# A change to a kernel

A Trainium2 kernel in Tile for eight cores. Each change is traced through the code before it is run; then its result is given, and at the end why.

## The inputs

From the reference program:

~~~python
D_MODEL = 1024
BATCH = 1
SEQ = 256
DEPTH = 1
DEC_BATCH = 1
DEC_SEQ = 1024
PAST_LEN = 128
N_ATTN_HEADS = 8
N_KV_HEADS = 2
ATTN_HEAD_DIM = 64
WINDOW = 128
ATTN_BLOCK = 128
ROPE_THETA = 10000.0
N_GLA_HEADS = 4
GLA_KEY_DIM = 64
GLA_VALUE_DIM = 128
GLA_GATE_RANK = 16
GLA_GATE_NORMALIZER = 16.0
GLA_CHUNK = 64
D_FF = 2816
EPS = 1e-6
ATTN_Q = N_ATTN_HEADS * ATTN_HEAD_DIM
ATTN_KV = N_KV_HEADS * ATTN_HEAD_DIM
GLA_QK = N_GLA_HEADS * GLA_KEY_DIM
GLA_V = N_GLA_HEADS * GLA_VALUE_DIM
MIX_WIDTH = ATTN_Q + GLA_V
IN_SPLIT_OFFSETS = [ATTN_Q, ATTN_Q + ATTN_KV, ATTN_Q + 2 * ATTN_KV, ATTN_Q + 2 * ATTN_KV + GLA_QK, ATTN_Q + 2 * ATTN_KV + 2 * GLA_QK, ATTN_Q + 2 * ATTN_KV + 2 * GLA_QK + GLA_V, ATTN_Q + 2 * ATTN_KV + 2 * GLA_QK + 2 * GLA_V, ATTN_Q + 2 * ATTN_KV + 2 * GLA_QK + 2 * GLA_V + GLA_GATE_RANK]
IN_PROJ_WIDTH = ATTN_Q + 2 * ATTN_KV + 2 * GLA_QK + 2 * GLA_V + 2 * GLA_GATE_RANK
kernel_name = 'hymba_swa_gla_macaron_encoder'
def setup_float32(seed: int = 0) -> dict:
    key = jax.random.key(0)
    ks = jax.random.split(key, 24)
    f32 = jnp.float32
    def w(k, shape, fan_in):
        return jax.random.normal(k, shape, f32) * (fan_in ** -0.5)
    def gain(k, shape):
        return 1.0 + 0.01 * jax.random.normal(k, shape, f32)
    return {
        'x_prompt': jax.random.normal(ks[0], (BATCH, SEQ, D_MODEL), f32),
        'x_sample': jax.random.normal(ks[1], (DEC_BATCH, DEC_SEQ, D_MODEL), f32),
        'norm_ffn1': gain(ks[2], (DEPTH, D_MODEL)),
        'w_ffn1_gate': w(ks[3], (DEPTH, D_MODEL, D_FF), D_MODEL),
        'w_ffn1_up': w(ks[4], (DEPTH, D_MODEL, D_FF), D_MODEL),
        'w_ffn1_down': w(ks[5], (DEPTH, D_FF, D_MODEL), D_FF),
        'norm_mix': gain(ks[6], (DEPTH, D_MODEL)),
        'w_in': w(ks[7], (DEPTH, D_MODEL, IN_PROJ_WIDTH), D_MODEL),
        'attn_sink': 0.5 * jax.random.normal(ks[8], (DEPTH, N_ATTN_HEADS), f32),
        'w_gla_decay_fwd': w(ks[9], (DEPTH, GLA_GATE_RANK, GLA_QK), GLA_GATE_RANK),
        'b_gla_decay_fwd': 0.1 * jax.random.normal(ks[10], (DEPTH, GLA_QK), f32),
        'w_gla_decay_bwd': w(ks[11], (DEPTH, GLA_GATE_RANK, GLA_QK), GLA_GATE_RANK),
        'b_gla_decay_bwd': 0.1 * jax.random.normal(ks[12], (DEPTH, GLA_QK), f32),
        'gla_out_norm': gain(ks[13], (DEPTH, GLA_VALUE_DIM)),
        'w_out': w(ks[14], (DEPTH, MIX_WIDTH, D_MODEL), MIX_WIDTH),
        'norm_ffn2': gain(ks[15], (DEPTH, D_MODEL)),
        'w_ffn2_gate': w(ks[16], (DEPTH, D_MODEL, D_FF), D_MODEL),
        'w_ffn2_up': w(ks[17], (DEPTH, D_MODEL, D_FF), D_MODEL),
        'w_ffn2_down': w(ks[18], (DEPTH, D_FF, D_MODEL), D_FF),
        'norm_final': gain(ks[19], (D_MODEL,)),
    }
def setup_float32(seed=0):
    import zlib
    import numpy as np
    out = dict(_drawn_inputs(seed))
    spreads = {}
    factors = {'norm_ffn1': 8.0,
     'norm_mix': 6.739,
     'attn_sink': 8.0,
     'b_gla_decay_fwd': 4.622,
     'b_gla_decay_bwd': 4.784,
     'gla_out_norm': 8.0,
     'norm_ffn2': 8.0,
     'norm_final': 5.676}
    for name, (base, spread) in spreads.items():
        noise = np.random.default_rng([zlib.crc32(name.encode()), seed]).standard_normal(out[name].shape)
        drawn = base * np.exp(spread * noise) if base else spread * noise
        out[name] = __import__('jax').numpy.asarray(drawn.astype(out[name].dtype))
    for name, factor in factors.items():
        out[name] = (out[name] * factor).astype(out[name].dtype)
    return out
def setup_inputs():
    return {k: jnp.asarray(v).astype(jnp.bfloat16) for k, v in setup_float32(0).items()}
~~~

## The kernel

This version passes the check below. Parts that the changes do not touch are left out, as marked.

~~~python
from contextlib import ExitStack
import numpy as np
import ml_dtypes
from concourse import bass, mybir
from concourse.libnrt import (
    PhysicalAddress,
    get_dma_mask_from_physical,
    logical_to_physical_core_id,
)
BF = mybir.dt.bfloat16
F32 = mybir.dt.float32
I32 = mybir.dt.int32
AF = mybir.ActivationFunctionType
OP = mybir.AluOpType
PE = mybir.EngineType.PE
ACT = mybir.EngineType.Activation
SP = mybir.EngineType.SP
POOL = mybir.EngineType.Pool
NT = 320
ARMS = 128
EPS = 1e-6
SUBS = ((128, 192), (0, 128))
BLK = ((0, 128), (128, 128), (256, 64))
# ... lines 24 to 95 left out
NWARM = 24
def kernel(tc, ins, outs):
    nc = tc.nc
    V, S, G, T, D = nc.vector, nc.scalar, nc.gpsimd, nc.tensor, nc.sync
# ... lines 100 to 102 left out
    def arm_peer(arm, lg):
        pp = logical_to_physical_core_id(lg, arm.node_id_4, trn_type="TRN2")
        pa = PhysicalAddress.from_phys(pp)
        mask = get_dma_mask_from_physical(arm.pa.phys, pp)
        return dict(pid=pa.pnc, routing_id=pa.rid, dma_engine_mask=mask)
    def incs(arm, src, dst):
        a = logical_to_physical_core_id(src, arm.node_id_4, trn_type="TRN2")
        b = logical_to_physical_core_id(dst, arm.node_id_4, trn_type="TRN2")
        return bin(get_dma_mask_from_physical(a, b)).count("1")
    with ExitStack() as es:
        sb = es.enter_context(tc.sbuf_pool(name="sb", bufs=1))
        wk = es.enter_context(tc.sbuf_pool(name="wk", bufs=2))
        pg = es.enter_context(tc.psum_pool(name="pg", bufs=2))
        pb = es.enter_context(tc.psum_pool(name="pb", bufs=4))
        def bank(name, dt=F32):
            return pb.tile([128, 512 if dt == F32 else 1024], dt, name=name, tag="b")
        def dbank(name):
            return pg.tile([128, 2, 512], F32, name=name, tag="gu")
# ... lines 121 to 123 left out
        def st(shape, dt, name, tag=None, til=None):
            a, b = ph[0], ph[0] if til is None else til
            size = int(np.prod(shape[1:])) * (4 if dt == F32 else 2)
            size = -(-size // 32) * 32
            if tag in tags:
                off = tags[tag]
            else:
                off = 0
                for o, e in sorted((o, e) for o, e, x, y in placed if x <= b and a <= y):
                    if off + size <= o:
                        break
                    off = max(off, e)
                if tag:
                    tags[tag] = off
            placed.append((off, off + size, a, b))
            return sb.tile(shape, dt, name=name, tag=name, offset=off)
        def wt(shape, dt, name, tag):
            return wk.tile(shape, dt, name=name, tag=tag)
        last_mm = [None]
        def keep(t, n):
            for i in range(n):
                T.matmul(t[:, 1, 320:512], lhsT=ones[:], rhs=xm[:, i % 8, 0:192], start=True, stop=True)
        def keep2(t, n):
            for i in range(n):
                T.matmul(t[:, 1, 384:512], lhsT=ones[:], rhs=ones[:], start=True, stop=True)
        def mm(out, lhsT, rhs, start, stop):
            last_mm[0] = T.matmul(out, lhsT=lhsT, rhs=rhs, start=start, stop=stop)
        def bc(ap, n):
            return ap.unsqueeze(1).to_broadcast([ap.shape[0], n, ap.shape[1]])
# ... lines 153 to 155 left out
        YP = ((0, 512), (512, 384), (896, 128))
        r3e = [st([128, w], BF, f"r3e_{i}", til=9) for i, (_, w) in enumerate(YP)]
        rk = st([128, 3, NT], BF, "rk", til=9)
        rdc = st([128, 3, 4], F32, "rdc", til=9)
# ... lines 160 to 169 left out
        def pair_sends(pairs):
            js = [(sems.pop(), dst, src) for dst, src in pairs]
            for arm in tc.SwitchCoreId([POOL], n=ARMS):
                peer = dict(
                    pid=arm.pa.pnc ^ 1,
                    routing_id=arm.pa.rid,
                    dma_engine_mask=get_dma_mask_from_physical(arm.pa.phys, arm.pa.phys ^ 1),
                )
                for sem, dst, src in js:
                    cc.remote_dma(dst, src, remote_sem=sem, **peer)
            return [lambda sem=sem, dst=dst: cc.wait_inc(sem, 16, acquire=[dst]) for sem, dst, src in js]
        def pair_send(dst, src):
            return pair_sends([(dst, src)])[0]
# ... lines 183 to 190 left out
        def rows8(nm):
            return ins[nm][:].flatten().rearrange("(a b) -> a b", b=128)
# ... lines 193 to 195 left out
        S.dma_start(out=idt[:], in_=tabs["cst"][:, 0:128])
        G.dma_start(out=grow1[:], in_=rows8("norm_ffn1"))
        D.dma_start(out=xp[:], in_=ins["x_prompt"][0, :, :])
        S.dma_start(out=xs[1][:], in_=ins["x_sample"][0, 128:256, :])
        S.preload_act_table_set("natural_log_exp_and_others")
        FC = ((0, 2), (2, 4), (4, 6), (6, 8), (8, 10), (10, 11))
        def make_gu(i, til):
            wg, wu, loads = [], [], []
            for c, (a, b) in enumerate(FC):
                for lst, nm in ((wg, "gate"), (wu, "up")):
                    lst.append(st([128, 8, (b - a) * 128], BF, f"w{i}{nm}{c}", tag=f"w{nm}{c}", til=til))
            for c, (a, b) in enumerate(FC):
                for lst, nm in ((wg, "gate"), (wu, "up")):
                    src = ins[f"w_ffn{i}_{nm}"][0].rearrange("(k p) f -> p k f", p=128)
# ... lines 210 to 212 left out
            def gate(k, f):
                c = [j for j, (a, b) in enumerate(FC) if a <= f < b][0]
                o = (f - FC[c][0]) * 128
                return wg[c][:, k, o : o + 128], wu[c][:, k, o : o + 128]
            return gate, loads
        def make_d(i, til):
            wd = [st([128, 1024], BF, f"w{i}d{k}", til=til) for k in range(11)]
            loads = [(wd[k][:], ins[f"w_ffn{i}_down"][0, k * 128 : k * 128 + 128, :]) for k in range(11)]
            return wd, loads
# ... lines 222 to 227 left out
        one = st([128, 1], F32, "one", til=9)
# ... lines 229 to 244 left out
        WK, WKS, WV, WGQ, WGK, WQ, WGG = 32, 160, 288, 608, 736, 864, 1120
        D.dma_start(out=win[:, :, 0:32], in_=w_in[:, :, 2304:2336])
        D.dma_start(out=win[:, :, 32:96], in_=w_in[:, :, bass.ds(par * 64 + 512, 64)])
        for i, nm in enumerate(("norm_mix", "norm_ffn2", "norm_final")):
            D.dma_start(out=grow[8 * i : 8 * i + 8, :], in_=rows8(nm))
        D.dma_start(out=grow[24:25, :], in_=ins["gla_out_norm"][:, :])
# ... lines 251 to 280 left out
        def pump(n):
            for o, i in late[:n]:
                d = D.dma_start(out=o, in_=i)
                tc.add_manual_dep(
                    d.ins,
                    last_mm[0].ins.name,
                    mybir.DependencyInfo(mybir.DependencyClass.Sync, mybir.DependencyReason.DATA),
                    reason="paced weight load",
                )
            del late[:n]
# ... lines 291 to 297 left out
        def warmup(n):
            for i in range(n):
                T.matmul(warm[:, i % 2, 0:128], lhsT=ones[:], rhs=ones[:], start=True, stop=True)
# ... lines 301 to 325 left out
        def rstat(ss, n, name, scale):
            ln = wt([128, NT], F32, "ln", "t1")
            S.activation(ln[:, 0:n], ss, AF.Ln, bias=eps[:], scale=scale)
            r = st([128, n], F32, name, til=ph[0] + (ph[0] == 3))
            S.activation(r[:], ln[:, 0:n], AF.Exp, scale=-0.5)
            return r
        ph[0] = 1
        h1 = st([128, 11, NT], BF, "h1", til=2)
        def gu1(gu, f, w):
            for k in range(8):
                mm(gu[:, w, 0:NT], gate1(k, f)[w], xg[:, k, :], k == 0, k == 7)
        def act1(gu, f):
            tmp = wt([128, 2, NT], BF, "gutmp", "t1")
            V.tensor_tensor(out=tmp[:], in0=gu[:, :, 0:NT], in1=bc(R1[:], 2), op=OP.mult)
            sl = wt([128, NT], BF, "slt", "t2")
            S.activation(sl[:], tmp[:, 0, :], AF.Silu)
            V.tensor_tensor(out=h1[:, f, :], in0=tmp[:, 1, :], in1=sl[:], op=OP.mult)
# ... lines 343 to 348 left out
        R1 = rstat(ss[:, 0:NT], NT, "R1", 1.0 / 1024)
        S.preload_act_table_set("silu_and_others")
        gu1(g01[0], 0, 1)
        act1(g01[0], 0)
        gu1(g01[1], 1, 1)
        act1(g01[1], 1)
        for f in range(2, 11):
# ... lines 356 to 358 left out
            act1(gu, f)
        S.preload_act_table_set("natural_log_exp_and_others")
        ph[0] = 2
        x1 = st([128, 8, NT], F32, "x1", til=9)
# ... lines 363 to 367 left out
        def down1(dn, m, ks):
            for k in ks:
                mm(dn[:, 0:NT], wd1[k][:, 128 * m : 128 * m + 128], h1[:, k, :], k == 0, k == 10)
                if m in (2, 4) and k == 4:
                    pump(2)
        def down1_out(dn, m):
            S.activation(s1[:, m, :], dn[:, 0:NT], AF.Copy, scale=0.5)
            V.scalar_tensor_tensor(
                out=x1[:, m, :], in0=dn[:, 0:NT], scalar=0.5, in1=xT[:, m, :], op0=OP.mult, op1=OP.add
            )
        def recv1(a, b):
            for m in range(a, b):
                V.tensor_tensor(out=x1[:, m, :], in0=x1[:, m, :], in1=r1[:, m, :], op=OP.add)
                if m not in XA:
                    V.tensor_scalar(out=xm[:, m, :], in0=x1[:, m, :], scalar1=gmix[:, m : m + 1], scalar2=None, op0=OP.mult)
        XA = ()
        def sq1(a, b):
            for m in range(a, b):
                if m in XA:
                    S.activation(xm[:, m, :], x1[:, m, :], AF.Copy, scale=gmix[:, m : m + 1])
                S.activation(xmq[:, m, :], x1[:, m, :], AF.Square)
        PIECES = ((0, 2), (2, 4), (4, 6), (6, 7), (7, 8))
# ... lines 390 to 396 left out
        gpb = bank("gpb")
        for pi, (a, b) in enumerate(PIECES[1:], 1):
            for m in range(a, b):
                dn = bank("dn")
# ... lines 401 to 423 left out
        ORD = ((2, 1, 0), (0, 1, 2))
        C = st([128, 4, 3], F32, "C")
# ... lines 426 to 437 left out
        R = rstat(ss[:, 0:NT], NT, "Rm", 1.0 / 1024)
# ... lines 439 to 445 left out
        def ring(dst, src, half=False):
            sem = sems.pop()
            for arm in tc.SwitchCoreId([POOL], n=ARMS):
                lg = arm.logical
                base, r = lg - lg % 8, lg % 8
                g, p = r // 2, r % 2
                for j in range(3):
                    to = (g + 3 - j) % 4
                    part = (src[:, 0:256] if to > g else src[:, 256:512]) if half else src[:]
                    cc.remote_dma(dst[:, j, :], part, remote_sem=sem, **arm_peer(arm, base + 2 * to + p))
                tot = sum(incs(arm, base + 2 * ((g + j) % 4) + p, lg) for j in (1, 2, 3))
                cc.wait_inc(sem, tot, acquire=[dst[:]])
        ring(rk, kr)
        pump(1)
        nm = st([128, 10], F32, "nm", til=5)
        den = st([128, 10], F32, "den", til=5)
# ... lines 462 to 464 left out
        def kpiece(b, j):
            i = b - 1 + j
            if i < 0:
                return rk[:, 2, 128:256], rv[2][:, 64:128]
            if i > 1:
                return rk[:, 0, 0:128], rv[0][:, 0:64]
            return kr[:, 128 * i : 128 * i + 128], va[:, i, :]
        JO = (0, 2, 1)
        def scores(b, hs):
            us_ = []
            for h in hs:
                e64 = slice(64 * (h % 2), 64 * (h % 2) + 64)
                sp = bank("sp")
                mm(sp[:, 0:256], ident, amask[:, 256 * b : 256 * b + 256], True, False)
                mm(sp[:, 384:385], ident, sinkb[:, h : h + 1], False, False)
                order = [1, 2, 0] if b == 0 else [0, 1, 2]
                for x, j in enumerate(order):
                    mm(
                        sp[:, 128 * JO[j] : 128 * JO[j] + 128], qr[e64, h // 2, 128 * b : 128 * b + 128], kpiece(b, j)[0][e64, :],
                        False, x == 2,
                    )
                us_.append((4 * b + h, sp))
            return us_
        def pscores():
            us_ = []
            for hp in range(2):
                sp = bank("sp")
                mm(sp[:, 64:256], ident, amask[:, 512:704], True, False)
                mm(sp[:, 256:257], ident, sinkb[:, 8 + hp : 9 + hp], False, False)
                for e in range(2):
                    e64 = slice(64 * e, 64 * e + 64)
                    for s in range(4):
                        rhs = kr[e64, 256:320] if s == 0 else rk[e64, s - 1, 256:320]
                        mm(sp[e64, 64 * s : 64 * s + 64], qr[e64, hp, 256:320], rhs, False, s == 3)
                us_.append((8 + hp, sp))
            return us_
        def smax(units, w):
            for u, sp in units:
                V.tensor_reduce(out=nm[:, u : u + 1], in_=sp[:, 0 : w + 1], axis=mybir.AxisListType.X, op=OP.max, negate=True)
        def sexp(units, w):
            ps = []
            for u, sp in units:
                p_ = st([128, 386], BF, f"p_{u}", tag=f"p_{u % 4}{u // 8}", til=5)
                S.activation(p_[:, 0 : w + 1], sp[:, 0 : w + 1], AF.Exp, bias=nm[:, u : u + 1], accum_out=den[:, u : u + 1])
                ps.append((u, p_))
            return ps
        def snorm(ps, eng=V):
            u0, u1 = ps[0][0], ps[-1][0] + 1
            V.reciprocal(rden[:, u0:u1], den[:, u0:u1])
            out = []
            for u, p_ in ps:
                rd = st([128, 128], BF, f"rd_{u}", tag=f"rd_{u % 4}{u // 8}", til=5)
                eng.tensor_scalar(out=rd[:], in0=ident, scalar1=rden[:, u : u + 1], scalar2=None, op0=OP.mult)
                out.append((p_, rd))
            return out
        def probs(b, hs, ps):
            pts = []
            for h, (p_, rd) in zip(hs, ps):
                tp = bank("ptp")
                for j in range(3):
                    mm(tp[:, 128 * j : 128 * j + 128], p_[:, 128 * JO[j] : 128 * JO[j] + 128], rd[:], True, True)
                pt = st([128, 384], BF, f"pt{b}{h}", tag=f"pt{h}", til=5)
                if b == 0 and h % 2:
                    S.copy(out=pt[:], in_=tp[:, 0:384])
                else:
                    V.tensor_copy(out=pt[:], in_=tp[:, 0:384])
                pts.append(pt)
            return pts
        def attend(b, pts, out):
            for h in range(4):
                e, hp = h % 2, h // 2
                for j in range(3):
                    mm(out[64 * e : 64 * e + 64, hp, :], kpiece(b, j)[1], pts[h][:, 128 * j : 128 * j + 128], j == 0, j == 2)
            (V.tensor_copy if b else S.copy)(out=oma[:, :, 128 * b : 128 * b + 128], in_=out)
# ... lines 539 to 552 left out
        def pattend(pts):
            for hp in range(2):
                for e in range(2):
                    for s in range(4):
                        vv = va[0:64, 2, :] if s == 0 else rv[s - 1][0:64, 128:192]
                        mm(
                            oT[64 * e : 64 * e + 64, hp, 256:320], vv, pts[hp][:, 128 * s + 64 * e : 128 * s + 64 * e + 64], s == 0, s == 3
                        )
            V.tensor_copy(out=oma[:, :, 256:320], in_=oT[:, :, 256:320])
        dq = dbank("dq")
        def qproj(j):
            for k in range(8):
                mm(dq[:, j, 0:NT], win[:, k, WQ + 128 * j : WQ + 128 * j + 128], xm[:, k, :], k == 0, k == 7)
        qproj(0)
        pump(1)
        sn = bank("sn")
        for i, (o, n) in enumerate(BLK):
            mm(sn[0:n, i : i + 1], R[0:1, o : o + n], one[0:1, 0:1], True, True)
        z01, z2 = bank("z01"), bank("z2")
        for i, (o, n) in enumerate(BLK):
            dst = z01[:, 256 * i : 256 * i + 256] if i < 2 else z2[0:64, 0:256]
            mm(dst, rT[:, o : o + n], wdec[:], True, True)
        qproj(1)
        pump(1)
        la = st([128, 3, 256], BF, "la")
        zz = ((z01, 0, 128, 512), (z2, 2, 64, 256))
# ... lines 579 to 597 left out
        for j, w in ((0, WGQ), (1, WGK)):
            for k in range(8):
                mm(dg[:, j, 0:NT], win[:, k, w : w + 128], xm[:, k, :], k == 0, k == 7)
            pump(1)
            if j == 0:
                qp = dbank("qp")
# ... lines 604 to 608 left out
        V.tensor_tensor(out=qr[:], in0=qc[:], in1=qs[:], op=OP.add)
        gqk = st([128, 2, NT], BF, "gqk")
        V.tensor_tensor(out=gqk[:], in0=dg[:, :, 0:NT], in1=bc(R[:], 2), op=OP.mult)
        def vblock(i):
            o, n = BLK[i]
            dvi = bank("dvi")
            for k in range(8):
                mm(dvi[0:n, 0:320], xm[:, k, o : o + n], win[:, k, WV : WV + 320], k == 0, k == 7)
            return dvi
        def vout(i, dvi):
            n = BLK[i][1]
            S.activation(gv[0:n, i, :], dvi[0:n, 64:320], AF.Copy, scale=rn[0:n, i : i + 1])
            V.tensor_scalar(out=va[0:n, i, :], in0=dvi[0:n, 0:64], scalar1=rn[0:n, i : i + 1], scalar2=None, op0=OP.mult)
        cb = dbank("cb")
        for i, (o, n) in enumerate(BLK):
            for d in range(2):
                tri = cst[:, 512 + 128 * d : 640 + 128 * d] if i < 2 else cst[0:64, 768 + 64 * d : 832 + 64 * d]
                ext = cst[:, 896:898] if i < 2 else cst[0:64, 898:900]
                lh = la[0:n, i, 128 * d : 128 * d + 128]
                mm(cb[:, d, o : o + n], lh, tri, True, True)
                mm(cb[:, d, 320 + 2 * i : 322 + 2 * i], lh, ext, True, True)
        sc = st([128, 2, 6], F32, "sc")
        S.activation(sc[:], cb[:, :, 320:326], AF.Exp)
        e2 = wt([128, 2, NT], BF, "e2", "t1")
        S.activation(e2[:], cb[:, :, 0:NT], AF.Exp, scale=-1.0)
        e1 = wt([128, 2, NT], BF, "e1", "t1")
        S.activation(e1[:], cb[:, :, 0:NT], AF.Exp, bias=ln8[:])
        dv0 = vblock(0)
        pump(1)
        vout(0, dv0)
        dt_ = st([128, 2, 3], F32, "dt")
        scv = sc[:].rearrange("p d (a b) -> p d a b", b=2)
        V.tensor_tensor(out=dt_[:], in0=scv[:, :, :, 0], in1=scv[:, :, :, 1], op=OP.mult)
        sdc = st([128, 4], F32, "sdc")
        gsd = sdc[:].rearrange("p (a b) -> p a b", b=2)
        V.tensor_tensor(out=gsd[:, :, 0:1], in0=dt_[:, :, 0:1], in1=dt_[:, :, 1:2], op=OP.mult)
        V.tensor_copy(out=gsd[:, :, 1:2], in_=dt_[:, :, 2:3])
        ring(rdc, sdc)
        ke = st([128, 2, NT], BF, "ke")
        V.tensor_tensor(out=ke[:], in0=bc(gqk[:, 1, :], 2), in1=e2[:], op=OP.mult)
        dsc = st([128, 8, 128], BF, "dsc")
        scf = st([128, 2], F32, "scf")
        for d in range(2):
            V.tensor_tensor(out=scf[:, d : d + 1], in0=sc[:, d, 2 * d + 1 - d : 2 * d + 2 - d], in1=dt_[:, d, 1 - d : 2 - d], op=OP.mult)
        for i in range(3):
            for d in range(2):
                (G if i == 1 else V).tensor_scalar(
                    out=dsc[:, 2 * i + d, :], in0=ident, scalar1=sc[:, d, 2 * i + 1 - d : 2 * i + 2 - d], scalar2=None, op0=OP.mult
                )
        for d in range(2):
            V.tensor_scalar(out=dsc[:, 6 + d, :], in0=ident, scalar1=scf[:, d : d + 1], scalar2=None, op0=OP.mult)
        qe = st([128, 2, NT], BF, "qe")
        V.tensor_tensor(out=qe[:], in0=bc(gqk[:, 0, :], 2), in1=e1[:], op=OP.mult)
        vout(1, vblock(1))
        pump(2)
        kn = st([128, 8, 128], BF, "kn")
        ktp = [bank("ktpa"), bank("ktpb")]
        for c in range(8):
            i2, d = (c // 2, c % 2) if c < 6 else (c - 6, c - 6)
            pos = (0, 1, 2, 3, 6, 7, 4, 5)[c]
            o2, n2 = BLK[i2]
            mm(ktp[pos // 4][0:n2, 128 * (pos % 4) : 128 * (pos % 4) + 128], ke[:, d, o2 : o2 + n2], dsc[:, c, :], True, True)
        S.copy(out=kn[:, 0:4, :].rearrange("p a b -> p (a b)"), in_=ktp[0][:])
        V.tensor_copy(out=kn[:, 4:6, :].rearrange("p a b -> p (a b)"), in_=ktp[1][:, 0:256])
        V.tensor_copy(out=kn[0:64, 6:8, :].rearrange("p a b -> p (a b)"), in_=ktp[1][0:64, 256:512])
        kd = st([128, 2], F32, "kd")
        V.tensor_tensor(out=kd[:, 0:1], in0=sc[:, 0, 2:3], in1=dt_[:, 0, 0:1], op=OP.mult)
        V.tensor_tensor(out=kd[:, 1:2], in0=sc[:, 1, 1:2], in1=dt_[:, 1, 1:2], op=OP.mult)
        vout(2, vblock(2))
        pump(1)
        sc1 = scores(1, (0, 1))
        smax(sc1, 384)
        gmask = bc(cst[:, 1024:1280], 2)
        am = [st([128, 4, 128], BF, f"am{h}") for h in range(2)]
        aps = dbank("ap")
        for h in range(2):
            for i in range(2):
                for d in range(2):
                    c = (2 * i + d) * 128
                    o = 128 * i
                    mm(
                        aps[:, h, c : c + 128], ke[64 * h : 64 * h + 64, d, o : o + 128], qe[64 * h : 64 * h + 64, d, o : o + 128], True, True
                    )
        us, up = bank("us"), bank("up")
        def ustate(dst, parts):
            for h in range(2):
                for x, (c, i) in enumerate(parts):
                    n = BLK[i][1]
                    mm(
                        dst[64 * h : 64 * h + 64, :], kn[0:n, c, 64 * h : 64 * h + 64],
                        gv[0:n, i, 128 * h : 128 * h + 128], x == 0, x == len(parts) - 1,
                    )
        ustate(us[:, 0:128], ((4, 0), (2, 1)))
        ustate(us[:, 256:384], ((5, 1), (1, 0)))
        ustate(us[:, 128:256], ((6, 2),))
        ustate(us[:, 384:512], ((7, 2),))
        ustate(up[:, 0:128], ((0, 0),))
        ustate(up[:, 128:256], ((3, 1),))
        S.copy(out=gs[:], in_=us[:])
        ring(gr, gs, half=True)
        ring(rvt, va[:].rearrange("p a b -> p (a b)"))
        for h in range(2):
            V.tensor_tensor(
                out=am[h][:].rearrange("p (a b) c -> p a (b c)", a=2),
                in0=aps[:, h, :].rearrange("p (a c) -> p a c", a=2), in1=gmask, op=OP.mult,
            )
        Us = st([128, 2, 128], F32, "Us")
        S.activation(Us[:, 0, :], up[:, 0:128], AF.Copy, scale=sc[:, 0, 2:3])
        S.activation(Us[:, 1, :], up[:, 128:256], AF.Copy, scale=sc[:, 1, 1:2])
        grv = rdc[:].rearrange("p j c -> p c j")
        for d in range(2):
            order = ORD[d]
            q2 = slice(2 * d, 2 * d + 2)
            V.tensor_scalar(
                out=C[:, q2, order[1]], in0=grv[:, q2, order[0]],
                scalar1=gm[:, 3 * d + order[1] : 3 * d + order[1] + 1], scalar2=None, op0=OP.mult,
            )
            V.scalar_tensor_tensor(
                out=C[:, q2, order[2]], in0=grv[:, q2, order[0]], scalar=gm[:, 3 * d + order[2] : 3 * d + order[2] + 1],
                in1=grv[:, q2, order[1]], op0=OP.mult, op1=OP.mult,
            )
        for c in range(4):
            for x, j in enumerate(ORD[c // 2][1:]):
                V.tensor_scalar(out=diag[:, c, j, :], in0=ident, scalar1=C[:, c, j : j + 1], scalar2=None, op0=OP.mult)
        e1a = sexp(sc1, 384)
        ps1 = snorm(e1a, G)
        dgg = dbank("dgg")
        def ggproj(j):
            for k in range(8):
                mm(dgg[:, j, 0:NT], win[:, k, WGG + 128 * j : WGG + 128 * j + 128], xm[:, k, :], k == 0, k == 7)
        ggproj(0)
        pump(2)
        ggproj(1)
        pump(2)
        sg = st([128, 2, NT], BF, "sg")
        gt = st([128, 2, NT], F32, "gt", tag="gt")
        gtb = st([128, 2, NT], BF, "gtb", tag="gtb")
        ggr = st([128, 2, NT], BF, "ggr")
        V.tensor_tensor(out=ggr[:], in0=dgg[:, :, 0:NT], in1=bc(R[:], 2), op=OP.mult)
        V.tensor_scalar(out=sg[:], in0=ggr[:], scalar1=-60.0, scalar2=None, op0=OP.max)
        S.activation(gt[:], sg[:], AF.Exp, scale=-1.0)
        sc1 = scores(1, (2, 3))
        smax(sc1, 384)
        og = dbank("og")
        sin = [bank("sina"), bank("sinb")]
        for c in range(4):
            for j in range(3):
                dst = sin[c % 2][:, 128 * (c // 2) : 128 * (c // 2) + 128]
                mm(dst, diag[:, c, j, :], gr[:, j, 128 * (c % 2) : 128 * (c % 2) + 128], j == 0, j == 2)
        SS = {}
        for d in range(2):
            for i in range(3):
                SS[d, i] = st([128, 128], BF, f"SS{d}{i}")
                src = sin[i == 2][:, 128 * d : 128 * d + 128]
                sc_ = sc[:, d, 2 * i + d : 2 * i + d + 1]
                if i == 1 - d:
                    V.scalar_tensor_tensor(out=SS[d, i][:], in0=src, scalar=kd[:, d : d + 1], in1=Us[:, d, :], op0=OP.mult, op1=OP.add)
                elif i == 2:
                    S.activation(SS[d, i][:], src, AF.Copy, scale=sc_)
                else:
                    V.tensor_scalar(out=SS[d, i][:], in0=src, scalar1=sc_, scalar2=None, op0=OP.mult)
        app = dgg[0:64, :, 320:448]
        for h in range(2):
            h64 = slice(64 * h, 64 * h + 64)
            for d in range(2):
                mm(app[:, h, 64 * d : 64 * d + 64], ke[h64, d, 256:320], qe[h64, d, 256:320], True, True)
        pump(1)
        for d in range(2):
            V.tensor_tensor(
                out=amp[0:64].rearrange("p (h d) c -> p h d c", d=2)[:, :, d, :],
                in0=app[:, :, 64 * d : 64 * d + 64],
                in1=bc(cst[0:64, 1024 + 128 * d : 1088 + 128 * d], 2),
                op=OP.mult,
            )
        e1b = sexp(sc1, 384)
        ps1 += snorm(e1b, G)
        S.activation(gt[:], gt[:], AF.Ln, bias=1.0)
        for h in range(2):
            for i, (o, n) in enumerate(BLK[:2]):
                for d in range(2):
                    mm(og[:, h, o : o + n], gv[:, i, 128 * h : 128 * h + 128], am[h][:, 2 * i + d, :], i + d == 0, False)
        for h in range(2):
            h64 = slice(64 * h, 64 * h + 64)
            for i, (o, n) in enumerate(BLK):
                for d in range(2):
                    mm(og[:, h, o : o + n], SS[d, i][h64, :], qe[h64, d, o : o + n], False, False)
        for h in range(2):
            for d in range(2):
                mm(og[:, h, 256:320], gv[:, 2, 128 * h : 128 * h + 128], amp[:, 2 * h + d, :], False, d == 1)
        pump(5)
        osq = st([128, 2, NT], BF, "osq")
        gt2 = st([128, 2, NT], BF, "gt2")
        S.activation(osq[:], og[:, :, 0:NT], AF.Square)
        S.activation(gtb[:], gt[:], AF.Exp, scale=-1.0)
        V.tensor_tensor(out=sg[:], in0=ggr[:], in1=gtb[:], op=OP.mult)
        V.scalar_tensor_tensor(out=gt2[:], in0=og[:, :, 0:NT], scalar=ggla, in1=sg[:], op0=OP.mult, op1=OP.mult)
        pt1 = probs(1, (0, 1), ps1[0:2])
        psc = pscores()
        pump(3)
        smax(psc, 256)
        pt1 += probs(1, (2, 3), ps1[2:4])
        epa = sexp(psc, 256)
        psp = snorm(epa)
        gln = st([128, 2, NT], BF, "gln", tag="gtb")
        glt = st([128, 2, NT], F32, "glt", tag="gt")
        gss = dbank("gss")
        for h in range(2):
            mm(gss[:, h, 0:NT], ones[:], osq[:, h, :], True, True)
        S.activation(glt[:], gss[:, :, 0:NT], AF.Ln, bias=eps[:], scale=1.0 / 128)
        S.activation(gln[:], glt[:], AF.Exp, scale=-0.5)
        V.tensor_tensor(out=omg[:], in0=gt2[:], in1=gln[:], op=OP.mult)
        oT = dbank("oT")
        attend(1, pt1, oT[:, :, 128:256])
        pump(3)
        ph[0] = 4
        wd2, ld2 = make_d(2, 9)
        late.extend(ld2)
        late.append((gfin[:], ins["norm_final"][:].partition_broadcast(128)))
        x2, xf, xfq = [], [], []
        for si, (o, n) in enumerate(SUBS):
            x2.append(x1[:, :, o : o + n])
            xf.append(st([128, 8, n], BF, f"xf_{si}", til=9))
            xfq.append(st([128, 8, n], BF, f"xfq_{si}", til=9))
        s2 = [st([128, 8, n], BF, f"s2_{i}") for i, (_, n) in enumerate(SUBS)]
        xb2 = st([128, 8, 128], BF, "xb2", til=9)
        omix = [oma[:, 0], oma[:, 1], omg[:, 0], omg[:, 1]]
        def oproj(si, items, kss=((2, 3), (0, 1))):
            o, n = SUBS[si]
            for ks in kss:
                for bank_ap, ms in items:
                    for x, m in enumerate(ms):
                        for k in ks:
                            mm(
                                bank_ap[:, x * n : x * n + n], wout[:, k, 128 * m : 128 * m + 128], omix[k][:, o : o + n],
                                x == 0 and k == 2, k == 1 and x == len(ms) - 1,
                            )
            return [(ms, b_[:, 0 : len(ms) * n].rearrange("p (m t) -> p m t", t=n)) for b_, ms in items]
        def oev(si, part):
            ms, ov = part
            sl_ = slice(ms[0], ms[-1] + 1)
            S.copy(out=s2[si][:, sl_, :], in_=ov)
        def oadd(si, part):
            ms, ov = part
            sl_ = slice(ms[0], ms[-1] + 1)
            V.tensor_tensor(out=x2[si][:, sl_, :], in0=ov, in1=x2[si][:, sl_, :], op=OP.add)
        def orecv(si, parts, r):
            base = parts[0][0][0]
            for ms, ov in parts:
                sl_ = slice(ms[0], ms[-1] + 1)
                V.tensor_tensor(out=x2[si][:, sl_, :], in0=x2[si][:, sl_, :], in1=r[:, ms[0] - base : ms[-1] + 1 - base, :], op=OP.add)
                for m in ms:
                    if m % 2 == 0:
                        V.tensor_scalar(out=xf[si][:, m, :], in0=x2[si][:, m, :], scalar1=gffn2[:, m : m + 1], scalar2=None, op0=OP.mult)
                    else:
                        S.activation(xf[si][:, m, :], x2[si][:, m, :], AF.Copy, scale=gffn2[:, m : m + 1])
        ppt = pprobs(psp)
        da = dbank("opa")
        ia = [(da[:, 0, :], (0, 1)), (da[:, 1, :], (2, 3))]
        oproj(0, ia, ((2, 3),))
        pattend(ppt)
        pa_ = oproj(0, ia, ((0, 1),))
        for p_ in pa_:
            oev(0, p_)
        wa = pair_send(r2[0][:], s2[0][:, 0:4, :])
        pb_ = oproj(0, [(bank("op_"), (4, 5)), (bank("op_"), (6, 7))])
        for p_ in pb_:
            oev(0, p_)
        wb = pair_send(r2[1][:], s2[0][:, 4:8, :])
        for p_ in pa_:
            oadd(0, p_)
        sc0 = scores(0, (0, 1))
        g0 = dbank("gu2")
        keep2(g0, 10)
        wa()
        orecv(0, pa_, r2[0])
        for p_ in pb_:
            oadd(0, p_)
        sc0 += scores(0, (2, 3))
        keep2(g0, 10)
        wb()
        orecv(0, pb_, r2[1])
        smax(sc0, 384)
        ph[0] = 5
        h2 = [st([128, 11, n], BF, f"h2_{si}") for si, (_, n) in enumerate(SUBS)]
        R2 = [None, None]
        def squares2(si):
            for m0 in range(0, 8, 4):
                S.activation(xfq[si][:, m0 : m0 + 4, :], x2[si][:, m0 : m0 + 4, :], AF.Square)
        def stat2(si):
            n = SUBS[si][1]
            ss = bank("ss3")
            for k in range(8):
                mm(ss[:, 0:n], ones[:], xfq[si][:, k, :], k == 0, k == 7)
            if si == 0:
                R2[si] = rstat(ss[:, 0:n], n, f"R2_{si}", 1.0 / 1024)
            else:
                nv_, na, r = (st([128, n], F32, f"q{c}") for c in range(3))
                ni = st([128, n], I32, "qi")
                V.tensor_scalar(out=nv_[:], in0=ss[:, 0:n], scalar1=1.0 / 1024, scalar2=EPS, op0=OP.mult, op1=OP.add)
                V.tensor_scalar(out=ni[:], in0=nv_[:].bitcast(I32), scalar1=1, scalar2=None, op0=OP.arith_shift_right)
                V.tensor_scalar(out=ni[:], in0=ni[:], scalar1=-1, scalar2=0x5F3759DF, op0=OP.mult, op1=OP.add)
                cur = ni[:].bitcast(F32)
                for it in range(3):
                    V.tensor_tensor(out=na[:], in0=cur, in1=cur, op=OP.mult)
                    V.scalar_tensor_tensor(out=na[:], in0=nv_[:], scalar=-0.5, in1=na[:], op0=OP.mult, op1=OP.mult)
                    V.scalar_tensor_tensor(out=r[:], in0=na[:], scalar=1.5, in1=cur, op0=OP.add, op1=OP.mult)
                    cur = r[:]
                R2[si] = r
        def gu2(si, f0, nf):
            n = SUBS[si][1]
            gu = dbank("gu2")
            for w in range(2):
                for f in range(f0, f0 + nf):
                    for k in range(8):
                        mm(gu[:, w, (f - f0) * n : (f - f0) * n + n], gate2(k, f)[w], xf[si][:, k, :], k == 0, k == 7)
            return gu
        def gu2_halves(gu, si, f0, nf):
            n = SUBS[si][1]
            for k0 in (0, 4):
                for w in range(2):
                    for f in range(f0, f0 + nf):
                        for k in range(k0, k0 + 4):
                            mm(
                                gu[:, w, (f - f0) * n : (f - f0) * n + n], gate2(k, f)[w], xf[si][:, k, :],
                                k == 0 and f == f0, k == 7 and f == f0 + nf - 1,
                            )
        def act2(si, f0, nf, gu):
            n = SUBS[si][1]
            tmp = wt([128, 2, 512], BF, "gutmp2", "t1")
            V.tensor_tensor(
                out=tmp[:, :, 0 : nf * n].rearrange("p w (f t) -> p w f t", t=n),
                in0=gu[:, :, 0 : nf * n].rearrange("p w (f t) -> p w f t", t=n),
                in1=R2[si][:].unsqueeze(1).unsqueeze(1).to_broadcast([128, 2, nf, n]),
                op=OP.mult,
            )
            sl = wt([128, 512], BF, "slt2", "t2")
            S.activation(sl[:, 0 : nf * n], tmp[:, 0, 0 : nf * n], AF.Silu)
            V.tensor_tensor(
                out=h2[si][:, f0 : f0 + nf, :].rearrange("p f t -> p (f t)"), in0=tmp[:, 1, 0 : nf * n], in1=sl[:, 0 : nf * n], op=OP.mult
            )
        tiles0 = [(f, min(2, 11 - f)) for f in range(0, 11, 2)]
        gu2_halves(g0, 0, *tiles0[0])
        pump(len(late) - 12)
        e0a = sexp(sc0[0:2], 384)
        squares2(0)
        stat2(0)
        e0a += sexp(sc0[2:4], 384)
        ps0 = snorm(e0a)
        g1 = gu2(0, *tiles0[1])
        pump(4)
        pt0 = probs(0, (0, 1, 2, 3), ps0)
        attend(0, pt0, bank("oT0")[:, 0:256].rearrange("p (a t) -> p a t", a=2))
        pc_ = oproj(1, [(bank("op_"), (0, 1, 2, 3)), (bank("op_"), (4, 5, 6, 7))])
        for p_ in pc_:
            oev(1, p_)
        wc = pair_send(r2[2][:], s2[1][:])
        for p_ in pc_:
            oadd(1, p_)
        S.preload_act_table_set("silu_and_others")
        act2(0, *tiles0[0], g0)
        act2(0, *tiles0[1], g1)
        act2(0, *tiles0[2], gu2(0, *tiles0[2]))
        pump(2)
        wc()
        orecv(1, pc_, r2[2])
        squares2(1)
        V.tensor_copy(out=xb2[:], in_=x2[1])
        act2(0, *tiles0[3], gu2(0, *tiles0[3]))
        pump(2)
        act2(0, *tiles0[4], gu2(0, *tiles0[4]))
        pump(2)
        stat2(1)
        act2(0, *tiles0[5], gu2(0, *tiles0[5]))
        pump(2)
        act2(1, 0, 2, gu2(1, 0, 2))
        s3 = [st([128, 8, 192], BF, "s3_0"), st([128, 1024], BF, "s3_1")]
        y0 = st([128, 8, 192], BF, "y0")
        y0q = st([128, 8, 192], BF, "y0q")
        def yrecv(m0):
            waits[5 + m0 // 4]()
            V.tensor_tensor(out=y0[:, m0 : m0 + 4, :], in0=x2[0][:, m0 : m0 + 4, :], in1=r3[m0 // 4][:], op=OP.add)
            S.activation(y0q[:, m0 : m0 + 4, :], y0[:, m0 : m0 + 4, :], AF.Square)
        for m0 in range(0, 8, 4):
            for ma in (m0, m0 + 2):
                dn = bank("dn2")
                dnv = dn[:, 0:384].rearrange("p (m t) -> p m t", t=192)
                for m in (ma, ma + 1):
                    for k in range(11):
                        mm(dnv[:, m - ma, :], wd2[k][:, 128 * m : 128 * m + 128], h2[0][:, k, :], k == 0, k == 10)
                S.activation(s3[0][:, ma : ma + 2, :], dnv, AF.Copy, scale=0.5)
                V.scalar_tensor_tensor(
                    out=x2[0][:, ma : ma + 2, :], in0=dnv, scalar=0.5, in1=x2[0][:, ma : ma + 2, :], op0=OP.mult, op1=OP.add
                )
                if ma == 4:
                    yrecv(0)
            waits.append(pair_send(r3[m0 // 4][:], s3[0][:, m0 : m0 + 4, :]))
        g1 = gu2(1, 2, 3)
        yrecv(4)
        ssn = st([128, 8], F32, "ssn")
        V.memset(ssn[:], 1.0)
        rr = st([128, 4], F32, "rr")
        sqj = st([128, 512], BF, "sqj")
        ssy = bank("ssy")
        yts = []
        OB = ((1, 0, 128), (2, 128, 64))
        for i, o, n in OB:
            yt = bank("yt", BF)
            for m in range(8):
                T.transpose(yt[0:n, 128 * m : 128 * m + 128], y0[:, m, o : o + n], ident)
            yts.append(yt)
            if i == 1:
                for i_, o_, n_ in OB:
                    for m in range(8):
                        mm(ssy[0:n_, i_ : i_ + 1], y0q[:, m, o_ : o_ + n_], ones[:, 0:1], m == 0, m == 7)
        col = {}
        for i, o, n in OB:
            col[i] = [st([128, 1], F32, f"n{c}{i}") for c in range(3)], st([128, 1], I32, f"ni{i}")
        for i, o, n in OB:
            (nv_, nh, na), ni = col[i]
            V.tensor_scalar(out=nv_[0:n], in0=ssy[0:n, i : i + 1], scalar1=1.0 / 1024, scalar2=EPS, op0=OP.mult, op1=OP.add)
            V.tensor_scalar(out=ni[0:n], in0=nv_[0:n].bitcast(I32), scalar1=1, scalar2=None, op0=OP.arith_shift_right)
            V.tensor_scalar(out=ni[0:n], in0=ni[0:n], scalar1=-1, scalar2=0x5F3759DF, op0=OP.mult, op1=OP.add)
            V.tensor_scalar(out=nh[0:n], in0=nv_[0:n], scalar1=-0.5, scalar2=None, op0=OP.mult)
        for it in range(3):
            for i, o, n in OB:
                (nv_, nh, na), ni = col[i]
                cur = rr[0:n, i : i + 1] if it else ni[0:n].bitcast(F32)
                V.scalar_tensor_tensor(out=na[0:n], in0=nh[0:n], scalar=cur, in1=cur, op0=OP.mult, op1=OP.mult)
                V.scalar_tensor_tensor(out=rr[0:n, i : i + 1], in0=na[0:n], scalar=1.5, in1=cur, op0=OP.add, op1=OP.mult)
        def gather(parts, late_=False):
            js = [(sems.pop(), *p) for p in parts]
            for arm in tc.SwitchCoreId([POOL, SP], n=ARMS):
                lg = arm.logical
                base, r = lg - lg % 8, lg % 8
                g, p = r // 2, r % 2
                for sem, buf, yo, n, sl, dsts in js:
                    hn = n // 2
                    o = p * hn + (64 * (g // 2) if n == 64 else 0)
                    slot = g % 2 if n == 64 else g
                    cc.remote_dma(buf[o : o + hn, slot, :], yo[p * hn : p * hn + hn, sl], remote_sem=sem, **arm_peer(arm, base))
                if r == 0:
                    for sem, buf, yo, n, sl, dsts in js:
                        cc.wait_inc(sem, sum(incs(arm, base + c, base) for c in range(8)), acquire=[buf[:]])
                        for dst, src in dsts:
                            D.dma_start(out=dst, in_=src)
        osm = outs[1][0].rearrange("(g t) d -> t g d", g=4)
        full = slice(0, 1024)
        for (i, o, n), yt in zip(OB, yts):
            yo = st([128, 1024], BF, f"yo{i}")
            V.scalar_tensor_tensor(out=yo[0:n, :], in0=yt[0:n, :], scalar=rr[0:n, i : i + 1], in1=gfin[0:n, :], op0=OP.mult, op1=OP.mult)
            if i == 1:
                gather([(fb[1], yo, n, full, [(osm[128:256, :, :], fb[1][:])])])
            else:
                gather([(fb[2], yo, n, full, [
                    (
                        outs[0][0, 128 * gh : 128 * gh + 128, :].rearrange("(g t) d -> t g d", g=2),
                        fb[2][64 * gh : 64 * gh + 64, :, :],
                    )
                    for gh in range(2)
                ])])
        act2(1, 2, 3, g1)
        act2(1, 5, 4, gu2(1, 5, 4))
        act2(1, 9, 2, gu2(1, 9, 2))
        S.preload_act_table_set("natural_log_exp_and_others")
        y1 = st([128, 1024], BF, "y1")
        yg = st([128, 1024], BF, "yg")
        yo0 = st([128, 1024], BF, "yo0")
        yes = []
        for i, (c0, w) in enumerate(YP):
            ye = bank("ye")
            yes.append(ye)
            for k in range(11):
                mm(ye[:, 0:w], h2[1][:, k, :], wd2[k][:, c0 : c0 + w], k == 0, k == 10)
                if k == 0:
                    for m in range(w // 128):
                        mm(ye[:, 128 * m : 128 * m + 128], xb2[:, c0 // 128 + m, :], ident, False, False)
            S.activation(s3[1][:, c0 : c0 + w], ye[:, 0:w], AF.Copy, scale=0.5)
        waits += pair_sends([(r3e[i][:], s3[1][:, c0 : c0 + w]) for i, (c0, w) in enumerate(YP)])
        bsum = st([128, 1], F32, "bsum")
        for i, (c0, w) in enumerate(YP):
            waits[7 + i]()
            cs = slice(c0, c0 + w)
            V.scalar_tensor_tensor(out=y1[:, cs], in0=yes[i][:, 0:w], scalar=0.5, in1=r3e[i][:], op0=OP.mult, op1=OP.add)
            S.activation(sqj[:, 0:w], y1[:, cs], AF.Square, accum_out=ssn[:, i : i + 1])
            if i == 1:
                V.tensor_tensor(out=bsum[:], in0=ssn[:, 0:1], in1=ssn[:, 1:2], op=OP.add)
                V.tensor_scalar(out=bsum[:], in0=bsum[:], scalar1=1.0 / 1024, scalar2=EPS, op0=OP.mult, op1=OP.add)
            V.tensor_tensor(out=yg[:, cs], in0=y1[:, cs], in1=gfin[:, cs], op=OP.mult)
        S.activation(rr[:, 0:1], ssn[:, 2:3], AF.Ln, bias=bsum[:], scale=1.0 / 1024)
        S.activation(rr[:, 0:1], rr[:, 0:1], AF.Exp, scale=-0.5)
        V.tensor_scalar(out=yo0[:, 0:512], in0=yg[:, 0:512], scalar1=rr[:, 0:1], scalar2=None, op0=OP.mult)
        S.activation(yo0[:, 512:1024], yg[:, 512:1024], AF.Copy, scale=rr[:, 0:1])
        hs = [slice(0, 512), slice(512, 1024)]
        gather([(fb0[h], yo0, 128, hs[h], [(osm[0:128, :, hs[h]], fb0[h][:])]) for h in range(2)])
~~~

## The check

Each version is built for the chip and then run in the instruction-level simulator with its race detector on. The run must end, and the outputs must be finite and agree with the reference within bounds. A version can fail by a data race, a semaphore race, a deadlock, NaN or inf, wrong values, a read of memory that it has not written, or a refusal by the build. The simulator fills memory that was never written with NaN and refuses most reads of bytes that still belong to an earlier tile. Tile gives a tile its slot at its first write; tiles of one tag take their slots in the order in which the code first writes them, while other ready work may be reordered; a deadlock over slots is found when the kernel is built.

## Change 1, to the kernel above

~~~diff
--- before.py
+++ after.py
@@ -806,9 +806,9 @@
         psc = pscores()
         pump(3)
         smax(psc, 256)
-        pt1 += probs(1, (2, 3), ps1[2:4])
         epa = sexp(psc, 256)
         psp = snorm(epa)
+        pt1 += probs(1, (2, 3), ps1[2:4])
         gln = st([128, 2, NT], BF, "gln", tag="gtb")
         glt = st([128, 2, NT], F32, "glt", tag="gt")
         gss = dbank("gss")
@@ -817,6 +817,7 @@
         S.activation(glt[:], gss[:, :, 0:NT], AF.Ln, bias=eps[:], scale=1.0 / 128)
         S.activation(gln[:], glt[:], AF.Exp, scale=-0.5)
         V.tensor_tensor(out=omg[:], in0=gt2[:], in1=gln[:], op=OP.mult)
+        sc0 = scores(0, (0, 1))
         oT = dbank("oT")
         attend(1, pt1, oT[:, :, 128:256])
         pump(3)
@@ -866,6 +867,8 @@
         ia = [(da[:, 0, :], (0, 1)), (da[:, 1, :], (2, 3))]
         oproj(0, ia, ((2, 3),))
         pattend(ppt)
+        smax(sc0, 384)
+        e0a = sexp(sc0, 384)
         pa_ = oproj(0, ia, ((0, 1),))
         for p_ in pa_:
             oev(0, p_)
@@ -876,15 +879,13 @@
         wb = pair_send(r2[1][:], s2[0][:, 4:8, :])
         for p_ in pa_:
             oadd(0, p_)
-        sc0 = scores(0, (0, 1))
+        sc0 = scores(0, (2, 3))
         g0 = dbank("gu2")
-        keep2(g0, 10)
+        keep2(g0, 12)
         wa()
         orecv(0, pa_, r2[0])
         for p_ in pb_:
             oadd(0, p_)
-        sc0 += scores(0, (2, 3))
-        keep2(g0, 10)
         wb()
         orecv(0, pb_, r2[1])
         smax(sc0, 384)
@@ -949,14 +950,17 @@
         tiles0 = [(f, min(2, 11 - f)) for f in range(0, 11, 2)]
         gu2_halves(g0, 0, *tiles0[0])
         pump(len(late) - 12)
-        e0a = sexp(sc0[0:2], 384)
+        e0a += sexp(sc0, 384)
         squares2(0)
         stat2(0)
-        e0a += sexp(sc0[2:4], 384)
         ps0 = snorm(e0a)
         g1 = gu2(0, *tiles0[1])
         pump(4)
         pt0 = probs(0, (0, 1, 2, 3), ps0)
+        S.preload_act_table_set("silu_and_others")
+        act2(0, *tiles0[0], g0)
+        g2 = gu2(0, *tiles0[2])
+        pump(2)
         attend(0, pt0, bank("oT0")[:, 0:256].rearrange("p (a t) -> p a t", a=2))
         pc_ = oproj(1, [(bank("op_"), (0, 1, 2, 3)), (bank("op_"), (4, 5, 6, 7))])
         for p_ in pc_:
@@ -964,21 +968,19 @@
         wc = pair_send(r2[2][:], s2[1][:])
         for p_ in pc_:
             oadd(1, p_)
-        S.preload_act_table_set("silu_and_others")
-        act2(0, *tiles0[0], g0)
         act2(0, *tiles0[1], g1)
-        act2(0, *tiles0[2], gu2(0, *tiles0[2]))
+        act2(0, *tiles0[2], g2)
+        act2(0, *tiles0[3], gu2(0, *tiles0[3]))
         pump(2)
         wc()
         orecv(1, pc_, r2[2])
         squares2(1)
         V.tensor_copy(out=xb2[:], in_=x2[1])
-        act2(0, *tiles0[3], gu2(0, *tiles0[3]))
-        pump(2)
         act2(0, *tiles0[4], gu2(0, *tiles0[4]))
         pump(2)
+        g5 = gu2(0, *tiles0[5])
         stat2(1)
-        act2(0, *tiles0[5], gu2(0, *tiles0[5]))
+        act2(0, *tiles0[5], g5)
         pump(2)
         act2(1, 0, 2, gu2(1, 0, 2))
         s3 = [st([128, 8, 192], BF, "s3_0"), st([128, 1024], BF, "s3_1")]
~~~

### Trace

1. The hunks in diff order.
 - `pt1 += probs(1, (2, 3), ps1[2:4])` moves behind `sexp(psc)`/`snorm(epa)` (tag "b", `pt2`, `pt3`).
 - `sc0 = scores(0, (0, 1))` moves ahead of `dbank("oT")` (two "b" banks held longer).
 - After `pattend`, `smax(sc0, 384)` and `e0a = sexp(sc0, 384)` are added (`nm`, `den` columns 0 and 1, tiles `p_0`, `p_1`).
 - Scores of heads 2 and 3 become the whole `sc0`; `keep2` runs 12 times, not 20.
 - `e0a += sexp(sc0, 384)` replaces the two sliced calls.
 - The silu preload, `act2(0, *tiles0[0], g0)`, `g2` and a `pump(2)` move ahead of `attend(0)`, `oproj(1)`, `oev(1)` and `pair_send(r2[2], s2[1])`.
 - Tile 3 moves ahead of `wc()`; `g5`'s matmuls precede `stat2(1)`.

2. Tag "b" has 4 slots. Does the first hunk hold too many? `probs(1,(0,1))` takes two, `pscores` two. The second `probs` needs the first two, freed by the copies to `pt`. `scores(0,(0,1))` then needs the two `psc` banks, whose last reader `sexp(psc, 256)` is now coded earlier. This closes.

3. From there the first `sc0` pair holds two slots until `e0a = sexp(sc0, 384)`. `pprobs` falls in between; its lines are left out (partly left out), so its count cannot be read. The `ptp` pair for heads 2 and 3 is freed by copies, so two slots are free for it. The `op_` pair follows once those are copied. Then `scores(0,(2,3))` takes the pair freed by the first `e0a`; PE waits for ACT, ACT for `smax`, and none of them needs the later scores. `ss3` needs one `op_`, freed by `oadd(0, pb_)`. The four `ptp` of `probs(0)` need the second `sexp`, coded before. No cycle in "b".

4. Tag "gu" has 2 slots: `gss`, `oT`, `opa`, `g0`, `g1`, `g2`, then tile 3. `g0` takes `oT`'s slot after `pattend`'s copy; `g1` takes `opa`'s after `oadd`. `g2` needs `g0`'s last read, the first `tensor_tensor` of `act2(0, *tiles0[0], g0)`, coded just before. Tile 3 needs `g1`, read by `act2(0, *tiles0[1], g1)`, also earlier. `g5` needs tile 3's slot, read earlier. The order by itself closes, provided that each `act2` can write its output.

5. Values: `sexp` yields units 0, 1 and then 2, 3, so `snorm(e0a)` covers `rden[:, 0:4]`. Tags `p_00` and `p_10` were last read by `probs(1, (0, 1), ...)`, coded before the new `sexp`; the tagged offset is reused and `p_4` already spans phases 3 to 5. `scores(0)` reads `rk`, `kr`, `qr`, `amask` and `sinkb`, all used before by `scores(1)` or `pscores`. Each score bank opens with one `start=True`; the later columns then find cleared bits and overwrite, as the Trainium skill's PSUM page describes for `first_mm`. Correct.

6. `keep2` writes columns 384 to 511 of plane 1, and `gu2_halves` uses 2*192 = 384 columns, so the columns are disjoint. Its `start=True` precedes the group in code and clears only bits. Closed.

7. Pumps: `pump(len(late) - 12)` leaves 12. Afterwards come 4 + 2 + 2 + 2 + 2 = 12, the same as before. The gate and up chunks for tile 2 are pumped before `g2`, and all 12 remaining loads (11 of `wd2`, one `gfin`) go out before the down projection. Closed.

8. ACT tables: Ln and Exp in `stat2(0)` and both `sexp` calls precede the silu preload. Copy and Square follow it, as Copy and Square in `orecv` and `squares2(1)` did already. Per the Trainium skill's ScalarE page, cheap functions are filler in every set. Closed.

9. SBUF lifetimes: which tile does the moved `act2` write for the first time? `h2[si][:, f0 : f0 + nf, :]`, so `h2[0]`, allocated at `ph[0] = 5`. Its neighbours are fixed by `st`: a new tile avoids only entries with `x <= b and a <= y`. `s2 = [st([128, 8, n], BF, f"s2_{i}") ...]` is allocated at phase 4 with no `til`, so its interval is (4, 4). For `h2[0]`, a = 5 and y = 4, so `5 <= 4` is false: the allocator regards both `s2` tiles as dead, although `s2[1]` is written at phase 5 by `oev(1, p_)`.

10. Did this matter before? Previously `oev(1)` and the send of `s2[1]` were coded ahead of `act2(0, *tiles0[0], g0)`, the first write of `h2[0]`. An overlap then meant only that `h2[0]` waited for the send. Now `h2[0]` is first written before `s2[1]`.

11. Do the bytes overlap? Sizes: `s2_0` is 8*192*2 = 3072, `s2_1` 8*128*2 = 2048, `h2_0` 11*192*2 = 4224. First fit puts `s2_0` in the lowest hole of at least 3072, so no lower hole of 4224 existed at phase 4. `s2_1` follows directly if its hole has 5120 bytes and no smaller hole of 2048 lies below; the eleven 2048-byte `wd2` tiles and the two 2048-byte `xf_1` and `xfq_1` were placed before and tend to have consumed such holes. Then phase 5 opens a hole of 5120 at `s2_0`, `h2_0` goes to its start, and its last 1152 bytes lie on `s2_1`. The full map depends on omitted tiles, so the overlap is likely, not proved.

12. With the overlap, run it forward. `h2[0]` takes the bytes at `act2` of tile 0, and is released only after the last `dn2` matmul, `mm(dnv[...], wd2[k]..., h2[0][:, k, :], ...)`. `oev(1)` needs the bytes for `s2[1]`, so it waits for that release. `dn2` is a "b" tile, first written after `ss3` of `stat2(1)`, since the tag's order is code order. That `ss3` needs `squares2(1)`, which needs `orecv(1)`, which needs `wc()`; and locally the "b" tiles `op_` of `pc_` stay held by the waiting `oev(1)`. `dn2` also reads all of `h2[0]`. So `s2[1]` waits for `h2[0]`, `h2[0]` for `dn2`, `dn2` for `ss3`, and `ss3` for `x2[1]`, which `orecv(1)` completes after the exchange of `s2[1]`. The cycle is closed, and a slot cycle is found at build.

13. Could reordering escape? Other ready work may move, but `h2[0]`'s first write takes its data only from `g0` and `R2[0]`, while `oev(1)` needs `pt0`, `attend(0)` and `oproj(1)`. `g2` also needs `g0` read. Nothing printed makes `s2[1]` go first.

14. Weighing: banks, pumps, semaphore order, tables and values close. The one open fault is the `s2` lifetime ending at phase 4 while `s2[1]` is now first written after `h2[0]`. It depends on a layout that is partly unseen but that first fit favours. The forecast is a deadlock over space found at build, with a pass if `h2_0` lands elsewhere.

Verdict before the run: it deadlocks (chance of passing: 40 in 100).

### Result

The version deadlocked.

~~~text
concourse.bass_interp.DeadlockException: Deadlock detected!
Tile s2_1_3972 (needed by I-4568, InstTensorCopy from kernel.py::850) is waiting for a slot of tag 's2_1' (without tag= or offset=, a tile's tag is its name) of pool 'sb' (bufs=1); live tiles on the bytes of that tag's free slots: h2_0_4353.
Tile gutmp2_4744 (needed by I-4745, InstTensorTensor from kernel.py::939) is waiting for a slot of tag 't1' of pool 'wk' (bufs=2); all of that tag's slots are held by gutmp2_4701, gutmp2_4706.
Tile gu2_4805 (needed by I-4806, InstMatmult from kernel.py::150) is waiting for a slot of tag 'gu' of pool 'pg' (bufs=2); all of that tag's slots are held by gu2_4711, gu2_4765.
If the tiles on a line above must be live at the same time, raise bufs= for their tag or give some of them another tag.
If tiles on the same bytes must be live at the same time, give one of them other bytes, for example with offset= or a larger ring window.
Core 0, ins I-4569, InstTensorCopy from kernel.py::850 deadlocked waiting for instruction I-4568, InstTensorCopy from kernel.py::850 to start in instruction I-4569
Core 0, ins I-4570, BassTileSwitchBlock from kernel.py::172 deadlocked waiting for instruction I-4568, InstTensorCopy from kernel.py::850 to complete in instruction I-4570
Core 0, ins I-4570, BassTileSwitchBlock from kernel.py::172 deadlocked waiting for instruction I-4569, InstTensorCopy from kernel.py::850 to complete in instruction I-4570
Core 0, ins I-4699, InstTensorTensor from kernel.py::854 deadlocked waiting for instruction I-4568, InstTensorCopy from kernel.py::850 to complete in instruction I-4699
Core 0, ins I-4700, InstTensorTensor from kernel.py::854 deadlocked waiting for instruction I-4569, InstTensorCopy from kernel.py::850 to complete in instruction I-4700
Core 0, ins I-4704, InstActivation from kernel.py::946 deadlocked waiting for instruction I-4569, InstTensorCopy from kernel.py::850 to start in instruction I-4704
[cut]
~~~

## Trying a fix

Steps 9 to 12 found it. The message proves step 11's likely overlap: `s2_1_3972`, needed by I-4568, waits on bytes of live `h2_0_4353`. The moved `act2(0, *tiles0[0], g0)` set it off. `s2[1]` needs a lifetime through phase 5; `s2[0]`, written and sent earlier, does not.

~~~diff
--- before.py
+++ after.py
@@ -831,5 +831,5 @@
             xf.append(st([128, 8, n], BF, f"xf_{si}", til=9))
             xfq.append(st([128, 8, n], BF, f"xfq_{si}", til=9))
-        s2 = [st([128, 8, n], BF, f"s2_{i}") for i, (_, n) in enumerate(SUBS)]
+        s2 = [st([128, 8, n], BF, f"s2_{i}", til=4 + i) for i, (_, n) in enumerate(SUBS)]
         xb2 = st([128, 8, 128], BF, "xb2", til=9)
         omix = [oma[:, 0], oma[:, 1], omg[:, 0], omg[:, 1]]
~~~

With its interval at (4, 5), `s2_1` keeps its offset and every tile placed at phase 5, `h2_0` included, must avoid its 2048 bytes. The copy then needs no release by `h2[0]`. The `t1` and `gu` waits follow from the same stall. The new risk is space: the phase 5 tiles may move upward, and the left-out tiles could fill SBUF or share bytes with `h2_0`. Most phase 3 tiles are dead by then, so a pass is likely. Chance of passing: 82 in 100.

The patched version passed the check.

The run confirms that the lifetime was at fault; the patched version was not run on a chip. The patch cures the fault and keeps every hunk. It gives up reuse of the bytes of `s2[1]` in phase 5. "every tile placed at phase 5" is too wide: with `if tag in tags:` a known tag keeps its offset untested. Allocating `h2` while `ph[0]` is still 4, with `til=5`, would also make the test see `s2`.

## Why change 1 failed

The cause is a byte lifetime declared too short. The rule is in `st`: a tile that it places afresh avoids only entries with `x <= b and a <= y`, phases written by hand that nothing compares with the order of the code. Before the change, `oev(1, p_)` and its send were coded ahead of any write of `h2[0]`, so shared bytes cost at most a wait. With `til=4 + i` the test for `h2` against `s2[1]` reads 5 <= 5 and holds.

On a chip. The build stops while the instructions are being ordered, so no program exists and nothing reaches a chip.

The trace in hindsight. Step 9 decided it, by running the test `x <= b and a <= y` with a = 5 and y = 4; step 10 rightly named the old order as the protection.

Step 11's placement was a guess over omitted tiles. The result settles that `h2_0` and `s2_1` share bytes, but not the figure of 1152. Step 12's way round, through `ss3` and the exchange, follows the code; the message shows a shorter one, in which the activation I-4704 must wait for the blocked copy I-4569 to start. Step 13's doubt is settled: `h2_0` was live first. Step 3 leaned on the unseen `pprobs`, and step 7 on the unseen loads in `late`; the patched version passed with both as they were.

To carry over. When a change moves the first write of a later phase's tile ahead of a write or a read of an earlier phase's tile, check the hand-declared lifetime (`til`) of the earlier phase's tile against the new order, since bytes may be shared by tiles that now live together.
